# A change to a kernel

A Trainium2 kernel in Tile. Each change is traced through the code before it is run; then its result is given, and at the end why.

## The inputs

From the reference program:

~~~python
D_MODEL = 1024
BATCH = 1
SEQ = 1024
DEPTH = 1
CHUNK = 64
EPS = 1e-6
D_MIX = D_MODEL
D_A = D_MIX // 2
A_HEADS = 4
A_HEAD_DIM = D_A // A_HEADS
GMLP_BLOCK = 128
D_B = D_MIX - D_A
B_HEADS = 4
B_KEY_DIM = D_B // B_HEADS
B_VAL_DIM = D_B // B_HEADS
D_BK = B_HEADS * B_KEY_DIM
D_BV = B_HEADS * B_VAL_DIM
D_IN = 2 * D_A + 2 * D_BK + 2 * D_BV
N_GROUPS = 4
EXPERTS_PER_GROUP = 8
N_EXPERTS = N_GROUPS * EXPERTS_PER_GROUP
TOP_K_IN_GROUP = 2
D_EXPERT = D_MODEL // 2
MOE_BLOCK = 256
kernel_name = "hybrid_gmlp_hgrn2_hiermoe_block"
_drawn_inputs = setup_inputs
def setup_inputs(seed: int = 0) -> dict:
    key = jax.random.key(seed)
    ks = jax.random.split(key, 20)
    nrm = jax.random.normal
    f32 = jnp.float32
    d = D_MODEL
    return {
        "x": nrm(ks[0], (BATCH, SEQ, d), f32),
        "norm1_gain": 1.0 + 0.05 * nrm(ks[1], (DEPTH, d), f32),
        "w_in": nrm(ks[2], (DEPTH, d, D_IN), f32) * d ** -0.5,
        "gmlp_v_gain": 1.0 + 0.05 * nrm(ks[3], (DEPTH, D_A), f32),
        "gmlp_w_s": nrm(ks[4], (DEPTH, A_HEADS, GMLP_BLOCK, GMLP_BLOCK), f32) * 0.5 * GMLP_BLOCK ** -0.5,
        "gmlp_b_s": 1.0 + 0.1 * nrm(ks[5], (DEPTH, A_HEADS, GMLP_BLOCK), f32),
        "hgrn_lower_bounds": 0.1 * nrm(ks[6], (DEPTH + 1, D_BK), f32),
        "hgrn_out_gain": 1.0 + 0.05 * nrm(ks[7], (DEPTH, D_BV), f32),
        "w_out": nrm(ks[8], (DEPTH, D_MIX, d), f32) * D_MIX ** -0.5,
        "norm2_gain": 1.0 + 0.05 * nrm(ks[9], (DEPTH, d), f32),
        "w_group_router": nrm(ks[10], (DEPTH, d, N_GROUPS), f32) * d ** -0.5,
        "b_group_router": 0.01 * nrm(ks[11], (DEPTH, N_GROUPS), f32),
        "w_expert_router": nrm(ks[12], (DEPTH, d, N_EXPERTS), f32) * d ** -0.5,
        "b_expert_router": 0.01 * nrm(ks[13], (DEPTH, N_EXPERTS), f32),
        "w_gate": nrm(ks[14], (DEPTH, N_EXPERTS, d, D_EXPERT), f32) * d ** -0.5,
        "w_up": nrm(ks[15], (DEPTH, N_EXPERTS, d, D_EXPERT), f32) * d ** -0.5,
        "w_down": nrm(ks[16], (DEPTH, N_EXPERTS, D_EXPERT, d), f32) * D_EXPERT ** -0.5,
        "final_gain": 1.0 + 0.05 * nrm(ks[17], (d,), f32),
    }
def setup_inputs(seed=0):
    import zlib
    import numpy as np
    out = dict(_drawn_inputs(seed))
    spreads = {}
    factors = {'gmlp_v_gain': 3.264,
     'hgrn_lower_bounds': 4.891,
     'b_group_router': 8.0,
     'b_expert_router': 3.679}
    for name, (base, spread) in spreads.items():
        noise = np.random.default_rng([zlib.crc32(name.encode()), seed]).standard_normal(out[name].shape)
        drawn = base * np.exp(spread * noise) if base else spread * noise
        out[name] = __import__('jax').numpy.asarray(drawn.astype(out[name].dtype))
    for name, factor in factors.items():
        out[name] = (out[name] * factor).astype(out[name].dtype)
    return out
~~~

## The kernel

This version passes the check below. Parts that the changes do not touch are left out, as marked.

~~~python
from contextlib import ExitStack
import concourse.bass as bass
import concourse.tile as tile
from concourse import mybir
from concourse.bass import ds
from concourse._compat import with_exitstack
F32 = mybir.dt.float32
F32R = mybir.dt.float32r
BF16 = mybir.dt.bfloat16
I32 = mybir.dt.int32
AF = mybir.ActivationFunctionType
OP = mybir.AluOpType
AX = mybir.AxisListType
PSUM = bass.MemoryType.PSUM
DRAM = bass.MemoryType.DRAM
P = 128
S = 1024
D = 1024
KT = D // P
NT = S // P
DIN = 3072
CH = 64
H = 4
NE = 32
# ... lines 25 to 34 stand in the diff
@with_exitstack
def body(ctx, tc, x, norm1_gain, w_in, v_gain, w_s, b_s, lower, out_gain, w_out, norm2_gain,
         w_gr, b_gr, w_er, b_er, w_gate, w_up, w_down, final_gain, out):
    nc = tc.nc
    V, A, T, G = nc.vector, nc.scalar, nc.tensor, nc.gpsimd
    x2, out2 = x[0], out[0]
    w_in2, w_out2 = w_in[0], w_out[0]
    wg3, wu3, wd3 = w_gate[0], w_up[0], w_down[0]
    def bc(src, n):
        return bass.AP(tensor=src.tensor, offset=src.offset, ap=[[0, P], [1, n]])
# ... lines 45 to 51 stand in the diff
    ident = const([P, P], F32, "ident")
    V.memset(ident, 1.0)
    G.affine_select(ident, ident, pattern=[[1, P]], compare_op=OP.is_equal, fill=0.0, base=0, channel_multiplier=-1)
    upto = const([P, P], I32, "upto")
    V.memset(upto, 1)
    G.affine_select(upto, upto, pattern=[[1, P]], compare_op=OP.is_ge, fill=0, base=0, channel_multiplier=-1)
    before_f = const([P, P], F32, "before_f")
    V.memset(before_f, 1.0)
    G.affine_select(before_f, before_f, pattern=[[1, P]], compare_op=OP.is_gt, fill=0.0, base=0, channel_multiplier=-1)
    before = const([P, P], BF16, "before")
    V.tensor_copy(before, before_f)
    ones = const([P, P], BF16, "ones")
    V.memset(ones, 1.0)
    ones_f = const([P, 1], F32, "ones_f")
    V.memset(ones_f, 1.0)
    eps = const([P, 1], F32, "eps")
    V.memset(eps, EPS)
    down8 = const([P, EPG], F32, "down8")
    G.iota(down8, pattern=[[-1, EPG]], base=EPG, channel_multiplier=0, allow_small_or_imprecise_dtypes=True)
    base_row = const([P, NE], F32, "base_row")
    G.iota(base_row, pattern=[[CAP, NE]], base=0, channel_multiplier=0, allow_small_or_imprecise_dtypes=True)
    vg = const([P, 512], F32, "vg")
    nc.scalar.dma_start(vg, bc(v_gain, 512))
    og = const([P, 512], F32, "og")
    nc.scalar.dma_start(og, bc(out_gain, 512))
    bs = const([P, H, P], F32, "bs")
    nc.scalar.dma_start(bs.rearrange("p a b -> p (a b)"), bc(b_s, 512))
    wr = const([P, KT, NG + NE], F32, "wr")
    nc.scalar.dma_start(wr[:, :, 0:NG], w_gr[0].rearrange("(k p) c -> p k c", p=P))
    nc.scalar.dma_start(wr[:, :, NG:], w_er[0].rearrange("(k p) c -> p k c", p=P))
    rb = const([P, NG + NE], F32, "rb")
    nc.scalar.dma_start(rb[:, 0:NG], bc(b_gr, NG))
# ... lines 84 to 90 stand in the diff
    def bank(tag, bufs=1, dt=F32):
        return ps.tile([P, 512], dt, name=tag, tag=tag, bufs=bufs)
    wstack = ExitStack()
    wpool = wstack.enter_context(tc.tile_pool(name="wpool", bufs=9, side="left"))
    mixh = wstack.enter_context(tc.tile_pool(name="mixh", bufs=1, side="left"))
    mhi, mlo = {}, {}
    def mix_tiles(pool, k):
        mhi[k] = pool.tile([P, S], F32R, name=f"mhi{k}")
        mlo[k] = pool.tile([P, S], F32R, name=f"mlo{k}")
    for h in range(H):
        mix_tiles(mixh, 4 + h)
    n1stack = ExitStack()
    n1pool = n1stack.enter_context(tc.tile_pool(name="n1pool", bufs=1, side="right"))
    nh = n1pool.tile([P, KT, S], F32R, name="nh")
    nl = n1pool.tile([P, KT, S], F32R, name="nl")
    hst = ExitStack()
    hp = hst.enter_context(tc.tile_pool(name="hp", bufs=1, side="left"))
    g1 = hp.tile([P, D], F32, name="g1", tag="b")
    nc.scalar.dma_start(g1, bc(norm1_gain, D))
# ... lines 110 to 122 stand in the diff
    def head_src(h):
        def f(k):
            return bass.AP(tensor=w_in2.tensor, offset=w_in2.offset + k * P * DIN + 1024 + h * P,
                           ap=[[DIN, P], [512, 4], [1, P]])
        return f
    def pair_src(p):
        def f(k):
            return bass.AP(tensor=w_in2.tensor, offset=w_in2.offset + k * P * DIN + p * 256,
                           ap=[[DIN, P], [512, 2], [1, 256]])
        return f
    def rstd(ss, n, pool, name, w):
        r = pool.tile([P, w], F32, name=name)
        A.activation(r, ss, AF.Sqrt, bias=eps, scale=1.0 / n)
        V.reciprocal(r, r)
        return r
    chunk = load_chunk(head_src(0))
    for t in range(NT):
        xt = hp.tile([P, D], F32, name="xt", tag=("qe", "ke")[t % 2])
        nc.sync.dma_start(xt, rows(x2, t * P, P))
        sq = hp.tile([P, D], F32, name="n1", tag=("ki", "q")[t % 2])
        ss = hp.tile([P, 1], F32, name="ss", bufs=2)
        A.activation(sq, xt, AF.Square, accum_out=ss)
        r = rstd(ss, D, hp, "rs", 1)
        V.scalar_tensor_tensor(sq, xt, r, g1, op0=OP.mult, op1=OP.mult)
        for half in range(2):
            pt = bank("tp", 2).rearrange("p (a b) -> p a b", a=4)
            for k in range(4):
                T.transpose(pt[:, k, :], sq[:, (4 * half + k) * P:(4 * half + k + 1) * P], ident)
            hi = nh[:, 4 * half:4 * half + 4, t * P:(t + 1) * P]
            split(hi, nl[:, 4 * half:4 * half + 4, t * P:(t + 1) * P], pt)
    def mm3(acc, k, n, lh, ll, rh, rl):
        T.matmul(acc, lh, rh, start=k == 0, stop=False)
        T.matmul(acc, lh, rl, start=False, stop=False)
        T.matmul(acc, ll, rh, start=False, stop=k == n - 1)
    def proj_t(chunk, c0, half):
        acc = bank("acc", 3)
        for k in range(KT):
            hi, lo = chunk[k]
            ts = slice(512 * half, 512 * half + 512)
            mm3(acc, k, KT, hi[:, c0:c0 + P], lo[:, c0:c0 + P], nh[:, k, ts], nl[:, k, ts])
        return acc
    def proj_n(chunk, t):
        acc = bank("acc", 3)[:, :256]
        for k in range(KT):
            hi, lo = chunk[k]
# ... lines 168 to 179 stand in the diff
        V.tensor_tensor(lt[:, i], lt[:, i], lm, op=OP.subtract)
    A.activation(lt, lt, AF.Exp)
    V.tensor_tensor(lm, lt[:, 0], lt[:, 1], op=OP.add)
    V.reciprocal(lm, lm)
    lb = hp.tile([P, H], F32, name="lb")
    V.tensor_tensor(lb, lt[:, 0], lm, op=OP.mult)
    lb1 = hp.tile([P, H], F32, name="lb1")
    V.tensor_scalar(lb1, lb, -1.0, 1.0, op0=OP.mult, op1=OP.add)
    wst = const([P, H, P], F32, "wst")
    ws_n = hp.tile([P, H, P], F32, name="ws_n", tag="sq", bufs=2)
    nc.scalar.dma_start(ws_n, w_s[0].rearrange("g i j -> i g j"))
    wsp = bank("tp", 2).rearrange("p (a b) -> p a b", a=H)
    for g in range(H):
        T.transpose(wsp[:, g, :], ws_n[:, g, :], ident)
# ... lines 194 to 197 left out
    for i in range(2):
        s_t = hp.tile([P, 4, P], F32, name=f"sc{i}")
        V.memset(s_t, 0.0)
        sc.append(s_t)
    def head(h, chunk, nxt, natural_first):
        nat = hp.tile([P, NT, 2, P], F32, name="nat")
        def naturals():
            for t in range(NT):
                acc = proj_n(chunk, t)
                A.copy(nat[:, t], acc)
        if natural_first:
            naturals()
        kk = hp.tile([P, S], F32, name="kk")
        q = hp.tile([P, S], F32, name="q")
        for half in range(2):
            acc = proj_t(chunk, P, half)
            A.activation(kk[:, 512 * half:512 * half + 512], acc, AF.Sigmoid)
        for half in range(2):
            acc = proj_t(chunk, 0, half)
            qs = q[:, 512 * half:512 * half + 512]
            A.activation(qs, acc, AF.Sigmoid)
            V.tensor_tensor(qs, acc, qs, op=OP.mult)
# ... lines 220 to 222 left out
        b = hp.tile([P, S], F32, name="b")
        V.tensor_scalar(kk, kk, lb1[:, h:h + 1], lb[:, h:h + 1], op0=OP.mult, op1=OP.add)
        A.activation(b, kk, AF.Ln)
        V.tensor_scalar(kk, kk, -1.0, 1.0, op0=OP.mult, op1=OP.add)
        b8 = b.rearrange("p (c j) -> p c j", j=8)
        for j in range(1, 8):
            V.tensor_tensor(b8[:, :, j], b8[:, :, j], b8[:, :, j - 1], op=OP.add)
        tot = hp.tile([P, S // 8], F32, name="tot")
        V.tensor_copy(tot, b8[:, :, 7])
        t8 = tot.rearrange("p (c j) -> p c j", j=8)
        for j in range(1, 8):
            V.tensor_tensor(t8[:, :, j], t8[:, :, j], t8[:, :, j - 1], op=OP.add)
        b64 = b.rearrange("p (c j i) -> p c j i", j=8, i=8)
        V.tensor_tensor(b64[:, :, 1:], b64[:, :, 1:], t8[:, :, 0:7, None].to_broadcast([P, S // CH, 7, 8]), op=OP.add)
        bc64 = b.rearrange("p (c i) -> p c i", i=CH)
        b2 = b.rearrange("p (t c i) -> p t c i", c=2, i=CH)
        k2 = kk.rearrange("p (t c i) -> p t c i", c=2, i=CH)
        q2 = q.rearrange("p (t c i) -> p t c i", c=2, i=CH)
        ke = hp.tile([P, S], F32, name="ke")
        V.tensor_tensor(ke.rearrange("p (c i) -> p c i", i=CH), bc64,
                        bc64[:, :, CH // 2 - 1:CH // 2].to_broadcast([P, S // CH, CH]), op=OP.subtract)
        qe = hp.tile([P, S], F32, name="qe")
        A.activation(qe, ke, AF.Exp)
        V.tensor_tensor(qe, q, qe, op=OP.mult)
        A.activation(ke, ke, AF.Exp, scale=-1.0)
        V.tensor_tensor(ke, kk, ke, op=OP.mult)
        qo = hp.tile([P, NT, CH], F32, name="qo")
        A.activation(qo, b2[:, :, 1], AF.Exp)
        V.tensor_tensor(qo, qo, q2[:, :, 1], op=OP.mult)
        ko = hp.tile([P, NT, CH], F32, name="ko")
        V.tensor_tensor(ko, b2[:, :, 0, CH - 1:CH].to_broadcast([P, NT, CH]), b2[:, :, 0], op=OP.subtract)
        A.activation(ko, ko, AF.Exp)
        V.tensor_tensor(ko, ko, k2[:, :, 0], op=OP.mult)
# ... lines 256 to 261 left out
        V.tensor_tensor(ki, kk, ki, op=OP.mult)
# ... lines 263 to 265 left out
        V.tensor_tensor(b, q, b, op=OP.mult)
# ... lines 267 to 271 left out
        for half in range(2):
            kn = hp.tile([P, 4, P], F32, name="kn", bufs=2)
            pt = bank("tp", 2).rearrange("p (a b) -> p a b", a=4)
# ... lines 275 to 285 left out
            sm = sc[half]
            V.copy_predicated(sm, upto[:, None, :].to_broadcast([P, 4, P]), sp)
            up = bank("up").rearrange("p (a b) -> p a b", a=4)
            op = bank("op").rearrange("p (a b) -> p a b", a=4)
            for i in range(4):
                t = 4 * half + i
                vt = nat[:, t, 0]
                T.matmul(op[:, i], sm[:, i], vt, start=True, stop=state is None)
                if state is not None:
                    T.matmul(op[:, i], bt[:, t], state, start=False, stop=True)
                if t == NT - 1:
                    break
                T.matmul(up[:, i], kn[:, i], vt, start=True, stop=True)
                new = hp.tile([P, P], F32, name="state", bufs=2)
                if state is None:
                    V.tensor_copy(new, up[:, i])
                else:
                    V.scalar_tensor_tensor(new, state, dec[:, t:t + 1], up[:, i], op0=OP.mult, op1=OP.add)
                state = new
            sq = hp.tile([P, 4, P], F32, name="sq", bufs=2)
            A.activation(sq, op, AF.Square)
            ss = hp.tile([P, 4], F32, name="ss4", bufs=2)
            V.tensor_reduce(ss, sq, axis=AX.X, op=OP.add)
            r = rstd(ss, P, hp, "rs4", 4)
            for i in range(4):
                V.scalar_tensor_tensor(sq[:, i], op[:, i], r[:, i:i + 1], gs[:, 4 * half + i], op0=OP.mult, op1=OP.mult)
            pt = bank("tp", 2).rearrange("p (a b) -> p a b", a=4)
            for i in range(4):
                T.transpose(pt[:, i, :], sq[:, i], ident)
            hs = slice(512 * half, 512 * half + 512)
            split(mhi[4 + h][:, hs], mlo[4 + h][:, hs], pt.rearrange("p a b -> p (a b)"))
        return following
    for h in range(H):
        nsrc = head_src(h + 1) if h + 1 < H else pair_src(0)
        chunk = head(h, chunk, lambda: load_chunk(nsrc), h == 0)
    hst.close()
    mixg = wstack.enter_context(tc.tile_pool(name="mixg", bufs=1, side="left"))
    for g in range(H):
        mix_tiles(mixg, g)
    gst = ExitStack()
    gp = gst.enter_context(tc.tile_pool(name="gp", bufs=1, side="left"))
    def wout_src(c):
        def f(k):
            return w_out2[k * P:(k + 1) * P, c * 512:(c + 1) * 512]
        return f
    for p in range(2):
        gv = gp.tile([P, NT, 2, P], F32, name="gv")
        ss = gp.tile([P, NT * 2], F32, name="ssv")
        for t in range(NT):
            acc = proj_n(chunk, t)
            A.activation(gv[:, t], acc, AF.Gelu)
            for g in range(2):
                s_ = gp.tile([P, P], F32, name="scr", bufs=2)
                V.scalar_tensor_tensor(s_, gv[:, t, g], 1.0, gv[:, t, g], op0=OP.mult, op1=OP.mult,
                                       accum_out=ss[:, 2 * t + g:2 * t + g + 1])
        r = rstd(ss, P, gp, "rsv", NT * 2)
        for t in range(NT):
            for g in range(2):
                cc = (2 * p + g) * P
                V.scalar_tensor_tensor(gv[:, t, g], gv[:, t, g], r[:, 2 * t + g:2 * t + g + 1], vg[:, cc:cc + P],
                                       op0=OP.mult, op1=OP.mult)
        for half in range(2):
            for g in range(2):
                gg = 2 * p + g
                acc = proj_t(chunk, g * P, half)
                u = gp.tile([P, 512], F32, name="u", bufs=2)
                A.activation(u, acc, AF.Gelu)
                mp = bank("sp").rearrange("p (a b) -> p a b", a=4)
                for i in range(4):
                    T.matmul(mp[:, i], gv[:, 4 * half + i, g], wst[:, gg], start=True, stop=True)
                m = gp.tile([P, 4, P], F32, name="m", bufs=2)
                V.tensor_tensor(m, mp, bs[:, None, gg, :].to_broadcast([P, 4, P]), op=OP.add)
                V.tensor_tensor(u, u, m.rearrange("p a b -> p (a b)"), op=OP.mult)
                hs = slice(512 * half, 512 * half + 512)
                split(mhi[gg][:, hs], mlo[gg][:, hs], u)
# ... lines 361 to 424 stand in the diff
        el = small(EPG, "el")
        V.tensor_reduce(el, sel.rearrange("p g e -> p e g"), axis=AX.X, op=OP.add)
        m1, o1 = first_max(el, EPG, "a")
# ... lines 428 to 434 stand in the diff
            V.tensor_tensor(full, gob, o[:, None, :].to_broadcast([P, NG, EPG]), op=OP.mult)
# ... lines 436 to 457 stand in the diff
        V.reciprocal(w[:, 0:2], w[:, 0:2])
# ... lines 459 to 621 stand in the diff
        "w_gate", "w_up", "w_down", "final_gain"]
_OUTS = [((1, 1024, 1024), "float32")]
def kernel(**inputs):
    import numpy as _np
    import concourse.bacc as _bacc
    import concourse.tile as _tile
    from concourse import mybir as _mybir
    from concourse.bass_utils import run_bass_kernel_spmd as _run
    nc = _bacc.Bacc("TRN2", target_bir_lowering=False, num_devices=1)
    arrays, args = {}, []
    for name in _INS:
        a = _np.ascontiguousarray(inputs[name])
        arrays[f"in_{name}_dram"] = a
        args.append(nc.dram_tensor(f"in_{name}_dram", a.shape, _mybir.dt.from_np(a.dtype), kind="ExternalInput").ap())
    for i, (shape, dtype) in enumerate(_OUTS):
        dt = _mybir.dt.from_np(_np.dtype(dtype))
        args.append(nc.dram_tensor(f"out_{i}_dram", shape, dt, kind="ExternalOutput").ap())
# ... lines 639 to 642 left out
~~~

## The check

Each version is built for the chip and then run in the instruction-level simulator with its race detector on. The run must end, and the outputs must be finite and agree with the reference within bounds. A version can fail by a data race, a semaphore race, a deadlock, NaN or inf, wrong values, a read of memory that it has not written, or a refusal by the build. The simulator fills memory that was never written with NaN and refuses most reads of bytes that still belong to an earlier tile. Tile gives a tile its slot at its first write; tiles of one tag take their slots in the order in which the code first writes them, while other ready work may be reordered; a deadlock over slots is found when the kernel is built.

## Change 1, to the kernel above

~~~diff
--- before.py
+++ after.py
@@ -25,10 +25,14 @@
 NG = 4
 EPG = 8
 FE = 512
-CAP = S
 SLOTS = 128
-MAXOV = 2 * S // SLOTS
+CAP = S + SLOTS
+MAXOV = 2 * S // SLOTS + NE
 NONE = 4096
+FIXED = 3
+N256 = 2
+N128 = 11
+NRAW = 8
 EPS = 1e-6
 def rows(ap, first, n):
     return ap[first:first + n, :]
@@ -45,7 +49,7 @@
     dram = ctx.enter_context(tc.tile_pool(name="dram", bufs=1, space=DRAM))
     n2_d = dram.tile([S, D], F32, name="n2_d")
     tab_d = dram.tile([NE * CAP, 4], I32, name="tab_d")
-    y_d = dram.tile([2 * S, D], F32, name="y_d")
+    h_d = dram.tile([S, D], F32, name="h_d")
     consts = ctx.enter_context(tc.tile_pool(name="consts", bufs=1, side="left"))
     def const(shape, dt, name):
         return consts.tile(shape, dt, name=name)
@@ -84,7 +88,7 @@
     nc.scalar.dma_start(rb[:, NG:], bc(b_er, NE))
     pay = const([P, NT, 2, 4], I32, "pay")
     G.iota(pay[:, :, :, 0], pattern=[[P, NT], [0, 2]], base=0, channel_multiplier=1)
-    G.iota(pay[:, :, :, 1], pattern=[[2 * P, NT], [1, 2]], base=0, channel_multiplier=2)
+    V.memset(pay[:, :, :, 1], 0)
     V.memset(pay[:, :, :, 3], 0)
     psum = ExitStack()
     ps = psum.enter_context(tc.tile_pool(name="ps", bufs=1, space=PSUM))
@@ -110,13 +114,13 @@
     def split(hi, lo, raw):
         A.copy(hi, raw)
         V.tensor_tensor(lo, raw, hi.bitcast(F32), op=OP.subtract)
-    def load_chunk(src):
+    def load_chunk(src, pool=None):
         tiles = []
         for k in range(KT):
             r = wpool.tile([P, 512], F32, name="wraw", bufs=3)
             nc.sync.dma_start(r, src(k))
-            hi = wpool.tile([P, 512], F32R, name="whi")
-            lo = wpool.tile([P, 512], F32R, name="wlo")
+            hi = (pool or wpool).tile([P, 512], F32R, name="whi", bufs=8 if pool else 9)
+            lo = (pool or wpool).tile([P, 512], F32R, name="wlo", bufs=8 if pool else 9)
             split(hi, lo, r)
             tiles.append((hi, lo))
         return tiles
@@ -168,12 +172,16 @@
             ts = slice(P * t, P * t + P)
             mm3(acc, k, KT, nh[:, k, ts], nl[:, k, ts], hi[:, 256:512], lo[:, 256:512])
         return acc
-    l8 = hp.tile([8, P], F32, name="l8")
-    nc.scalar.dma_start(l8, lower.rearrange("l (h p) -> (l h) p", p=P))
+    l8 = hp.tile([16, P], F32, name="l8")
+    nc.scalar.dma_start(l8[0:8], lower.rearrange("l (h p) -> (l h) p", p=P))
+    nc.scalar.dma_start(l8[8:16], norm2_gain[0].rearrange("(k p) -> k p", p=P))
     lp = bank("tp", 2)
-    T.transpose(lp[:, :8], l8, ident[:8, :8])
+    T.transpose(lp[:, :16], l8, ident[:16, :16])
     lt = hp.tile([P, 2, H], F32, name="lt")
     V.tensor_copy(lt.rearrange("p a b -> p (a b)"), lp[:, :8])
+    g2c = const([P, KT], F32, "g2c")
+    V.tensor_copy(g2c, lp[:, 8:16])
+    V.tensor_tensor(wr, wr, g2c[:, :, None].to_broadcast([P, KT, NG + NE]), op=OP.mult)
     lm = hp.tile([P, H], F32, name="lm")
     V.tensor_tensor(lm, lt[:, 0], lt[:, 1], op=OP.max)
     for i in range(2):
@@ -361,64 +369,45 @@
         chunk = load_chunk(pair_src(1) if p == 0 else wout_src(0))
     gst.close()
     n1stack.close()
-    rest = ctx.enter_context(tc.tile_pool(name="rest", bufs=1, side="right"))
-    hres = []
-    for t in range(NT):
-        ht = rest.tile([P, D], F32, name=f"h{t}")
-        nc.sync.dma_start(ht, rows(x2, t * P, P))
-        hres.append(ht)
     rst = ExitStack()
-    rp = rst.enter_context(tc.tile_pool(name="rp", bufs=1, side="right"))
+    rp = rst.enter_context(tc.tile_pool(name="rp", bufs=1, side="right", reuse_waits="tile"))
     g2 = rp.tile([P, D], F32, name="g2")
     nc.scalar.dma_start(g2, bc(norm2_gain, D))
+    fill = rp.tile([P, 288], I32, name="fill")
+    V.memset(fill, NONE)
+    for i in range(NE * CAP * 4 // (P * 288)):
+        nc.gpsimd.dma_start(tab_d.rearrange("(i p r) c -> i p (r c)", p=P, r=72)[i], fill)
     korder = [4, 5, 6, 7, 0, 1, 2, 3]
-    fill = rp.tile([P, NE * CAP * 4 // P], I32, name="fill")
-    G.memset(fill, NONE)
-    pre = nc.gpsimd.dma_start(tab_d.rearrange("(p r) c -> p (r c)", p=P), fill)
-    def oproj(c, t, chunk):
-        acc = bank("acc", 3)
-        for j, k in enumerate(korder):
-            ts = slice(P * t, P * t + P)
-            hi, lo = chunk[k]
-            mm3(acc, j, KT, mhi[k][:, ts], mlo[k][:, ts], hi, lo)
-        V.tensor_tensor(hres[t][:, c * 512:(c + 1) * 512], hres[t][:, c * 512:(c + 1) * 512], acc, op=OP.add)
     asum = rp.tile([P, NE], BF16, name="asum", bufs=2)
     V.memset(asum, 0.0)
     scatters = []
-    def route(t, asum):
-        ht = hres[t]
-        n2 = rp.tile([P, D], F32, name="n2", bufs=2)
-        ss = rp.tile([P, 1], F32, name="ssr", bufs=2)
-        A.activation(n2, ht, AF.Square, accum_out=ss)
-        r = rstd(ss, D, rp, "rsr", 1)
-        V.scalar_tensor_tensor(n2, ht, r, g2, op0=OP.mult, op1=OP.mult)
-        nc.sync.dma_start(rows(n2_d, t * P, P), n2)
-        nt = rp.tile([P, KT, P], F32, name="n2t", bufs=2)
-        for half in range(2):
-            pt = bank("tp", 2).rearrange("p (a b) -> p a b", a=4)
-            for k in range(4):
-                T.transpose(pt[:, k, :], n2[:, (4 * half + k) * P:(4 * half + k + 1) * P], ident)
-            A.copy(nt[:, 4 * half:4 * half + 4], pt)
+    spacer = rp.tile([1, 1], F32, name="spacer")
+    chunk2 = load_chunk(wout_src(1), rp)
+    def oproj_mm(t, c, part, acc):
+        ts = slice(P * t, P * t + P)
+        for j in range(4 * part, 4 * part + 4):
+            k = korder[j]
+            hi, lo = (chunk, chunk2)[c][k]
+            mm3(acc, j, KT, mhi[k][:, ts], mlo[k][:, ts], hi, lo)
+    def small(w, name, dt=F32):
+        return rp.tile([P, w], dt, name=name, bufs=2)
+    def first_max(vals, n, name):
+        mx = small(1, name + "m")
+        V.tensor_reduce(mx, vals, axis=AX.X, op=OP.max)
+        oh = small(n, name + "o")
+        V.scalar_tensor_tensor(oh, vals, mx, down8[:, 0:n], op0=OP.is_equal, op1=OP.mult)
+        m2 = small(1, name + "n")
+        V.tensor_reduce(m2, oh, axis=AX.X, op=OP.max)
+        V.tensor_scalar(oh, oh, m2, None, op0=OP.is_equal)
+        return mx, oh
+    def route_logits(t, ht, hT, r):
         lg = bank("sp")[:, :NG + NE]
         for k in range(KT):
-            T.matmul(lg, nt[:, k], wr[:, k], start=k == 0, stop=k == KT - 1)
-        def small(w, name, dt=F32):
-            return rp.tile([P, w], dt, name=name, bufs=2)
+            T.matmul(lg, hT[:, k], wr[:, k], start=k == 0, stop=k == KT - 1)
         L = small(NG + NE, "L")
-        V.tensor_tensor(L, lg, rb, op=OP.add)
+        V.scalar_tensor_tensor(L, lg, r, rb, op0=OP.mult, op1=OP.add)
         gl = L[:, 0:NG]
-        def first_max(vals, n, name):
-            mx = small(1, name + "m")
-            V.tensor_reduce(mx, vals, axis=AX.X, op=OP.max)
-            oh = small(n, name + "o")
-            V.scalar_tensor_tensor(oh, vals, mx, down8[:, 0:n], op0=OP.is_equal, op1=OP.mult)
-            m2 = small(1, name + "n")
-            V.tensor_reduce(m2, oh, axis=AX.X, op=OP.max)
-            V.tensor_scalar(oh, oh, m2, None, op0=OP.is_equal)
-            return mx, oh
         gm, goh = first_max(gl, NG, "g")
-        ex = small(NG + 1, "ex")
-        V.tensor_scalar(ex[:, 0:NG], gl, gm, None, op0=OP.subtract)
         sel = rp.tile([P, NG, EPG], F32, name="sel", bufs=2)
         gob = goh[:, :, None].to_broadcast([P, NG, EPG])
         V.tensor_tensor(sel, L[:, NG:].rearrange("p (g e) -> p g e", g=NG), gob, op=OP.mult)
@@ -428,7 +417,10 @@
         el2 = small(EPG, "el2")
         V.scalar_tensor_tensor(el2, o1, -3.0e38, el, op0=OP.mult, op1=OP.add)
         m2, o2 = first_max(el2, EPG, "b")
+        ex = small(NG + 1, "ex")
+        V.tensor_scalar(ex[:, 0:NG], gl, gm, None, op0=OP.subtract)
         V.tensor_tensor(ex[:, NG:NG + 1], m2, m1, op=OP.subtract)
+        A.activation(ex, ex, AF.Exp)
         oh = []
         for i, o in enumerate((o1, o2)):
             full = rp.tile([P, NG, EPG], F32, name=f"full{i}", bufs=2)
@@ -436,22 +428,13 @@
             oh.append(full.rearrange("p g e -> p (g e)"))
         at = small(NE, "at", BF16)
         V.tensor_tensor(at, oh[0], oh[1], op=OP.add)
+        return ex, oh, at
+    def route_rank(t, asum, ex, oh, at):
         rk = bank("up")[:, :NE]
         T.matmul(rk, before, at, start=True, stop=False)
         T.matmul(rk, ones, asum, start=False, stop=True)
         new = rp.tile([P, NE], BF16, name="asum", bufs=2)
         V.tensor_tensor(new, asum, at, op=OP.add)
-        row = small(NE, "row")
-        V.tensor_tensor(row, rk, base_row, op=OP.add)
-        idx = []
-        for i in range(2):
-            scr = small(NE, "scr2")
-            rf = small(1, f"rf{i}")
-            V.scalar_tensor_tensor(scr, oh[i], 1.0, row, op0=OP.mult, op1=OP.mult, accum_out=rf)
-            ri = small(1, f"ri{i}", I32)
-            V.tensor_copy(ri, rf)
-            idx.append(ri)
-        A.activation(ex, ex, AF.Exp)
         w = small(4, "w")
         V.tensor_reduce(w[:, 0:1], ex[:, 0:NG], axis=AX.X, op=OP.add)
         V.tensor_scalar(w[:, 1:2], ex[:, NG:NG + 1], 1.0, None, op0=OP.add)
@@ -459,163 +442,341 @@
         pf = pay.bitcast(F32)
         V.tensor_tensor(pf[:, t, 0, 2:3], w[:, 0:1], w[:, 1:2], op=OP.mult)
         V.tensor_tensor(pf[:, t, 1, 2:3], pf[:, t, 0, 2:3], ex[:, NG:NG + 1], op=OP.mult)
+        row = small(NE, "row")
+        V.tensor_tensor(row, rk, base_row, op=OP.add)
         for i in range(2):
+            scr = small(NE, "scr2")
+            rf = small(1, f"rf{i}")
+            V.scalar_tensor_tensor(scr, oh[i], 1.0, row, op0=OP.mult, op1=OP.mult, accum_out=rf)
+            ri = small(1, f"ri{i}", I32)
+            V.tensor_copy(ri, rf)
+            G.memset(spacer, 0.0)
             st = nc.gpsimd.indirect_dma_start(
-                out=tab_d[:, :], out_offset=bass.IndirectOffsetOnAxis(ap=idx[i][:, :1], axis=0),
+                out=tab_d[:, :], out_offset=bass.IndirectOffsetOnAxis(ap=ri[:, :1], axis=0),
                 in_=pay[:, t, i, :], in_offset=None)
             for other in scatters:
                 tc.declare_no_dep(st.ins, other.ins, reason="every row is written once")
             scatters.append(st)
         return new
-    for t in range(NT):
-        oproj(0, t, chunk)
-    chunk = load_chunk(wout_src(1))
-    for t in range(NT):
-        oproj(1, t, chunk)
-        asum = route(t, asum)
+    man = ExitStack()
+    man.enter_context(tc.manual_schedule())
+    st8 = {}
+    def tile_h(t):
+        ht = rp.tile([P, D], F32, name="ht", bufs=3)
+        nc.scalar.dma_start(ht, rows(x2, t * P, P))
+        return ht
+    def post(t, ht):
+        n2 = rp.tile([P, D], F32, name="n2", bufs=2)
+        ss = rp.tile([P, 1], F32, name="ssr", bufs=2)
+        A.activation(n2, ht, AF.Square, accum_out=ss)
+        r = rstd(ss, D, rp, "rsr", 1)
+        return n2, r
+    def transposes(t, ht):
+        hT = rp.tile([P, KT, P], F32, name="hT", bufs=2)
+        for half in range(2):
+            pt = bank("tp", 2).rearrange("p (a b) -> p a b", a=4)
+            for k in range(4):
+                T.transpose(pt[:, k, :], ht[:, (4 * half + k) * P:(4 * half + k + 1) * P], ident)
+            A.copy(hT[:, 4 * half:4 * half + 4], pt)
+        return hT
+    hts = {0: tile_h(0), 1: tile_h(1)}
+    for t in range(NT + 1):
+        if t + 2 < NT:
+            hts[t + 2] = tile_h(t + 2)
+        if t < NT:
+            acc0 = bank("acc", 3)
+            oproj_mm(t, 0, 0, acc0)
+        if t > 0:
+            hT = transposes(t - 1, hts[t - 1])
+        if t < NT:
+            oproj_mm(t, 0, 1, acc0)
+            V.tensor_tensor(hts[t][:, 0:512], hts[t][:, 0:512], acc0, op=OP.add)
+        if t > 0:
+            n2, r = st8[t - 1]
+            rt = route_logits(t - 1, hts[t - 1], hT, r)
+        if t < NT:
+            acc1 = bank("acc", 3)
+            oproj_mm(t, 1, 0, acc1)
+            oproj_mm(t, 1, 1, acc1)
+        if t > 0:
+            asum = route_rank(t - 1, asum, *rt)
+        if t < NT:
+            V.tensor_tensor(hts[t][:, 512:], hts[t][:, 512:], acc1, op=OP.add)
+            st8[t] = post(t, hts[t])
+            n2, r = st8[t]
+            V.scalar_tensor_tensor(n2, hts[t], r, g2, op0=OP.mult, op1=OP.mult)
+            nc.gpsimd.dma_start(rows(n2_d, t * P, P), n2)
+            nc.gpsimd.dma_start(rows(h_d, t * P, P), hts[t])
+    def col(w, name, dt=F32):
+        return const([NE, w], dt, name)
     cp = bank("sp")
-    T.matmul(cp[:NE, 0:1], asum, ones[:, 0:1], start=True, stop=True)
-    cnt = const([NE, 1], I32, "cnt")
-    nb = const([NE, 1], F32, "nb")
-    V.tensor_scalar(cnt, cp[:NE, 0:1], -1.0, None, op0=OP.add)
-    V.tensor_single_scalar(cnt, cnt, 7, op=OP.arith_shift_right)
-    V.tensor_scalar(nb, cnt, 0.0, None, op0=OP.max)
+    T.matmul(cp[:NE, 0:NE], ones[:, 0:NE], asum, start=True, stop=True)
+    T.matmul(cp[:NE, 64:65], asum, ones[:, 0:1], start=True, stop=True)
+    ecol = col(1, "ecol")
+    erow = col(NE, "erow")
+    jj = col(MAXOV, "jj")
+    key, keyr, frow, fcol = col(1, "key"), col(NE, "keyr"), col(NE, "frow"), col(1, "fcol")
+    G.iota(ecol, pattern=[[0, 1]], base=0, channel_multiplier=1, allow_small_or_imprecise_dtypes=True)
+    G.iota(erow, pattern=[[1, NE]], base=0, channel_multiplier=0, allow_small_or_imprecise_dtypes=True)
+    G.iota(jj, pattern=[[1, MAXOV]], base=0, channel_multiplier=0, allow_small_or_imprecise_dtypes=True)
+    for src, f in ((ecol, fcol), (erow, frow)):
+        V.tensor_scalar(f, src, float(FIXED), 65536.0, op0=OP.is_lt, op1=OP.mult)
+        V.tensor_tensor(f, f, src, op=OP.subtract)
+    V.scalar_tensor_tensor(key, cp[:NE, 64:65], 32.0, fcol, op0=OP.mult, op1=OP.add)
+    V.scalar_tensor_tensor(keyr, cp[:NE, 0:NE], 32.0, frow, op0=OP.mult, op1=OP.add)
+    fx = col(1, "fx")
+    fxr = col(NE, "fxr")
+    V.tensor_scalar(fx, ecol, float(FIXED), -32.0, op0=OP.is_lt, op1=OP.mult)
+    V.tensor_scalar(fxr, erow, float(FIXED), -32.0, op0=OP.is_lt, op1=OP.mult)
+    V.scalar_tensor_tensor(key, cp[:NE, 64:65], fx, key, op0=OP.mult, op1=OP.add)
+    V.tensor_tensor(fxr, cp[:NE, 0:NE], fxr, op=OP.mult)
+    V.tensor_tensor(keyr, keyr, fxr, op=OP.add)
+    pos = col(1, "pos")
+    gt = col(NE, "gt")
+    V.tensor_scalar(gt, keyr, key, None, op0=OP.is_gt)
+    V.tensor_reduce(pos, gt, axis=AX.X, op=OP.add)
+    poh = col(NE, "poh")
+    V.tensor_scalar(poh, erow, pos, None, op0=OP.is_equal)
+    op_ = bank("op")
+    T.matmul(op_[:1, 0:NE], ecol, poh, start=True, stop=True)
+    ordi = const([1, NE], I32, "ordi")
+    V.tensor_copy(ordi, op_[:1, 0:NE])
+    cap = col(1, "cap")
+    c2 = col(1, "c2")
+    V.tensor_scalar(cap, pos, float(FIXED + N256 + N128), 64.0, op0=OP.is_lt, op1=OP.mult)
+    V.tensor_scalar(c2, pos, float(FIXED + N256), 128.0, op0=OP.is_lt, op1=OP.mult)
+    V.tensor_tensor(cap, cap, c2, op=OP.add)
+    V.tensor_scalar(c2, pos, float(FIXED), -128.0, op0=OP.is_lt, op1=OP.mult)
+    V.tensor_tensor(cap, cap, c2, op=OP.add)
+    V.tensor_scalar(cap, cap, 64.0, None, op0=OP.add)
+    nbi = col(1, "nbi", I32)
+    nb = col(1, "nb")
+    V.tensor_tensor(nb, cp[:NE, 64:65], cap, op=OP.subtract)
+    V.tensor_scalar(nbi, nb, float(SLOTS - 1), 0.0, op0=OP.add, op1=OP.max)
+    V.tensor_single_scalar(nbi, nbi, 7, op=OP.arith_shift_right)
+    V.tensor_copy(nb, nbi)
     pp = bank("up")
     T.matmul(pp[:NE, 0:1], before_f[:NE, :NE], nb, start=True, stop=True)
-    lo = const([NE, 2], F32, "lo")
+    lo = col(2, "lo")
     V.tensor_copy(lo[:, 0:1], pp[:NE, 0:1])
     V.tensor_tensor(lo[:, 1:2], lo[:, 0:1], nb, op=OP.add)
-    jj = const([NE, MAXOV], F32, "jj")
-    G.iota(jj, pattern=[[1, MAXOV]], base=0, channel_multiplier=0, allow_small_or_imprecise_dtypes=True)
-    ecol = const([NE, 1], F32, "ecol")
-    G.iota(ecol, pattern=[[0, 1]], base=0, channel_multiplier=1, allow_small_or_imprecise_dtypes=True)
-    ind = const([NE, MAXOV], F32, "ind")
-    tm = const([NE, MAXOV], F32, "tm")
+    ind = col(MAXOV, "ind")
+    tm = col(MAXOV, "tm")
     V.tensor_scalar(ind, jj, lo[:, 0:1], None, op0=OP.is_ge)
     V.tensor_scalar(tm, jj, lo[:, 1:2], None, op0=OP.is_lt)
     V.tensor_tensor(ind, ind, tm, op=OP.mult)
-    V.tensor_scalar(tm, jj, lo[:, 0:1], None, op0=OP.subtract)
-    er = const([NE, 1], F32, "er")
-    V.tensor_scalar(er, ecol, float(CAP), float(SLOTS), op0=OP.mult, op1=OP.add)
-    V.tensor_scalar(tm, tm, float(SLOTS), er, op0=OP.mult, op1=OP.add)
-    V.tensor_tensor(tm, tm, ind, op=OP.mult)
+    V.tensor_scalar(tm, jj, lo[:, 0:1], float(SLOTS), op0=OP.subtract, op1=OP.mult)
+    er = col(1, "er")
+    V.scalar_tensor_tensor(er, ecol, float(CAP), cap, op0=OP.mult, op1=OP.add)
+    V.scalar_tensor_tensor(tm, tm, er, ind, op0=OP.add, op1=OP.mult)
     ovp = bank("op")
     T.matmul(ovp[:1, 0:MAXOV], ecol, ind, start=True, stop=True)
-    T.matmul(ovp[:1, 32:32 + MAXOV], ones_f[:NE], tm, start=True, stop=True)
-    T.matmul(ovp[:1, 64:65], ones_f[:NE], nb, start=True, stop=True)
-    ovi = const([1, 65], I32, "ovi")
+    T.matmul(ovp[:1, 64:64 + MAXOV], ones_f[:NE], tm, start=True, stop=True)
+    T.matmul(ovp[:1, 128:129], ones_f[:NE], nb, start=True, stop=True)
+    ovi = const([1, 129], I32, "ovi")
     V.memset(ovi, 0)
     V.tensor_copy(ovi[:, 0:MAXOV], ovp[:1, 0:MAXOV])
-    V.tensor_copy(ovi[:, 32:32 + MAXOV], ovp[:1, 32:32 + MAXOV])
-    V.tensor_copy(ovi[:, 64:65], ovp[:1, 64:65])
+    V.tensor_copy(ovi[:, 64:64 + MAXOV], ovp[:1, 64:64 + MAXOV])
+    V.tensor_copy(ovi[:, 128:129], ovp[:1, 128:129])
     rst.close()
     wstack.close()
     psum.close()
     est = ExitStack()
     ep = est.enter_context(tc.tile_pool(name="ep", bufs=1, side="left", reuse_waits="tile"))
-    eps_ = est.enter_context(tc.tile_pool(name="eps", bufs=1, space=PSUM, reuse_waits="tile"))
+    ps2 = est.enter_context(tc.tile_pool(name="ps2", bufs=1, space=PSUM, reuse_waits="tile"))
     xgs = []
-    for i in range(2):
+    for i in range(4):
         xt = ep.tile([P, D], F32, name=f"xg{i}")
         V.memset(xt, 0.0)
         xgs.append(xt)
-    yscat = []
-    def granule(src):
-        r = ep.tile([P, 2048], F32, name="eraw", bufs=9)
-        nc.sync.dma_start(r, src)
-        parts = []
-        for c in range(2):
-            hi = ep.tile([P, 1024], F32R, name="ehi", bufs=4)
-            lo = ep.tile([P, 1024], F32R, name="elo", bufs=4)
-            split(hi, lo, r[:, 1024 * c:1024 * c + 1024])
-            parts.append((hi, lo))
-        return parts
-    def expert(n, row0, wgs, wus, wds, in_loop=False):
-        sl = ep.tile([P, 4], I32, name="sl", bufs=3)
-        nc.gpsimd.dma_start(sl, row0)
-        xg = xgs[n % 2]
-        nc.gpsimd.indirect_dma_start(
-            out=xg, out_offset=None, in_=n2_d[:, :],
-            in_offset=bass.IndirectOffsetOnAxis(ap=sl[:, 0:1], axis=0), bounds_check=S - 1, oob_is_err=False)
-        xh = ep.tile([P, KT, P], F32R, name="xh", bufs=2)
-        xl = ep.tile([P, KT, P], F32R, name="xl", bufs=2)
-        xv = xg.rearrange("p (c k) -> p k c", k=KT)
-        for half in range(2):
-            pt = eps_.tile([P, 4, P], F32, name="xt", bufs=2)
+    nblk = [0]
+    SP, POOL = mybir.EngineType.SP, mybir.EngineType.Pool
+    def acc2():
+        return ps2.tile([P, 512], F32, name="acc2", bufs=6)
+    def tp2():
+        return ps2.tile([P, 4, P], F32, name="tp2", bufs=2)
+    def slots(st, row, m):
+        sl = ep.tile([P, 4], I32, name="sl", bufs=8)
+        nc.sync.dma_start(sl[:m], tab_d[row, :])
+        st["sl"].append((sl, m))
+    def gather(st):
+        for sl, m in st["sl"]:
+            xg = xgs[nblk[0] % 4]
+            nblk[0] += 1
+            nc.gpsimd.indirect_dma_start(
+                out=xg[:m], out_offset=None, in_=n2_d[:, :],
+                in_offset=bass.IndirectOffsetOnAxis(ap=sl[:m, 0:1], axis=0), bounds_check=S - 1, oob_is_err=False)
+            st["xg"].append(xg)
+    def xT(st):
+        for (sl, m), xg in zip(st["sl"], st["xg"]):
+            xh = ep.tile([P, KT, P], F32R, name="xh", bufs=4)
+            xl = ep.tile([P, KT, P], F32R, name="xl", bufs=4)
+            xv = xg.rearrange("p (c k) -> p k c", k=KT)
+            for half in range(2):
+                pt = tp2()
+                for k in range(4):
+                    T.transpose(pt[:, k, :m], xv[:m, 4 * half + k, :], ident[:m, :m])
+                hs = slice(4 * half, 4 * half + 4)
+                split(xh[:, hs, :m], xl[:, hs, :m], pt[:, :, :m])
+            st["x"].append((xh, xl))
+    def hT_(st):
+        for (sl, m), hh in zip(st["sl"], st["h"]):
+            hv = hh.rearrange("p (c k) -> p k c", k=4)
+            pt = tp2()
             for k in range(4):
-                T.transpose(pt[:, k, :], xv[:, 4 * half + k, :], ident)
-            hs = slice(4 * half, 4 * half + 4)
-            split(xh[:, hs], xl[:, hs], pt)
-        def project(src, name):
-            acc = eps_.tile([P, FE], F32, name=name, tag=name, bufs=1)
-            w3 = src.rearrange("(p k) f -> p k f", k=KT)
-            for half in range(2):
-                parts = granule(w3[:, 4 * half:4 * half + 4, :].rearrange("p k f -> p (k f)"))
-                for k in range(4):
-                    kk = 4 * half + k
-                    hi, lo = parts[k // 2]
-                    fs = slice((k % 2) * FE, (k % 2 + 1) * FE)
-                    mm3(acc, kk, KT, xh[:, kk], xl[:, kk], hi[:, fs], lo[:, fs])
-            return acc
-        ga = project(wgs, "ga")
-        hh = ep.tile([P, FE], F32, name="hh", bufs=2)
-        A.activation(hh, ga, AF.Silu)
-        ua = project(wus, "ua")
-        V.tensor_tensor(hh, ua, hh, op=OP.mult)
-        hv = hh.rearrange("p (c k) -> p k c", k=4)
-        pt = eps_.tile([P, 4, P], F32, name="htp", bufs=1)
-        for k in range(4):
-            T.transpose(pt[:, k, :], hv[:, k, :], ident)
-        hhi = ep.tile([P, 4, P], F32R, name="hhi", bufs=2)
-        hlo = ep.tile([P, 4, P], F32R, name="hlo", bufs=2)
-        split(hhi, hlo, pt)
-        ya = [eps_.tile([P, 512], F32, name=f"ya{c}") for c in range(2)]
-        w3 = wds.rearrange("(p k) d -> p k d", k=4)
-        for half in range(2):
-            parts = granule(w3[:, 2 * half:2 * half + 2, :].rearrange("p k d -> p (k d)"))
-            for k in range(2):
-                kk = 2 * half + k
-                hi, lo = parts[k]
+                T.transpose(pt[:, k, :m], hv[:m, k, :], ident[:m, :m])
+            hhi = ep.tile([P, 4, P], F32R, name="hhi", bufs=3)
+            hlo = ep.tile([P, 4, P], F32R, name="hlo", bufs=3)
+            split(hhi[:, :, :m], hlo[:, :, :m], pt[:, :, :m])
+            st["hT"].append((hhi, hlo))
+    def w_ap(w, e, k):
+        src = w[e] if isinstance(e, int) else w[ds(e, 1)].rearrange("o r c -> (o r) c")
+        return src.rearrange("(p k) c -> p (k c)", k=k)
+    def raw(st, which, half):
+        w, k = ((wg3, 8), (wu3, 8), (wd3, 4))[which]
+        r = ep.tile([P, 2048], F32, name="eraw", bufs=NRAW)
+        nc.sync.dma_start(r, w_ap(w, st["e"], k)[:, 2048 * half:2048 * half + 2048])
+        return r
+    def esplit(r, c):
+        hi = ep.tile([P, 1024], F32R, name="ehi", bufs=4)
+        lo = ep.tile([P, 1024], F32R, name="elo", bufs=4)
+        split(hi, lo, r[:, 1024 * c:1024 * c + 1024])
+        return hi, lo
+    def unit_mm(st, which, q, hi, lo):
+        if q == 0:
+            n = 2 if which == 2 else 1
+            st["acc"][which] = [[acc2() for _ in range(n)] for _ in st["sl"]]
+        for b, (sl, m) in enumerate(st["sl"]):
+            acc = st["acc"][which][b]
+            if which < 2:
+                xh, xl = st["x"][b]
+                for k in range(2):
+                    kk = 2 * q + k
+                    fs = slice(k * FE, (k + 1) * FE)
+                    mm3(acc[0][:m], kk, KT, xh[:, kk, :m], xl[:, kk, :m], hi[:, fs], lo[:, fs])
+            else:
+                hhi, hlo = st["hT"][b]
                 for c in range(2):
                     cs = slice(c * 512, c * 512 + 512)
-                    mm3(ya[c], kk, 4, hhi[:, kk], hlo[:, kk], hi[:, cs], lo[:, cs])
-        y = ep.tile([P, D], F32, name="y", bufs=2)
-        wt = sl.bitcast(F32)[:, 2:3]
-        for c in range(2):
-            A.mul(y[:, c * 512:(c + 1) * 512], ya[c], wt)
-        st = nc.gpsimd.indirect_dma_start(
-            out=y_d[:, :], out_offset=bass.IndirectOffsetOnAxis(ap=sl[:, 1:2], axis=0),
-            in_=y, in_offset=None, bounds_check=2 * S - 1, oob_is_err=False)
-        if not in_loop:
-            for other in yscat:
-                tc.declare_no_dep(st.ins, other.ins, reason="every row is written once")
-            yscat.append(st)
-    for e in range(NE):
-        expert(e, tab_d[e * CAP:e * CAP + SLOTS, :], wg3[e], wu3[e], wd3[e])
-    n_ov = nc.values_load(ovi[:, 64:65], min_val=0, max_val=MAXOV)
+                    mm3(acc[c][:m], q, 4, hhi[:, q, :m], hlo[:, q, :m], hi[:, cs], lo[:, cs])
+    def unit_post(st, which, q):
+        if q < 3:
+            return
+        for b, (sl, m) in enumerate(st["sl"]):
+            acc = st["acc"][which][b]
+            if which == 0:
+                hh = ep.tile([P, FE], F32, name="hh", bufs=3)
+                A.activation(hh[:m], acc[0][:m], AF.Silu)
+                st["h"].append(hh)
+            elif which == 1:
+                hh = st["h"][b]
+                V.tensor_tensor(hh[:m], acc[0][:m], hh[:m], op=OP.mult)
+            else:
+                y = ep.tile([P, D], F32, name="y", bufs=2)
+                wt = sl.bitcast(F32)[:m, 2:3]
+                for c in range(2):
+                    A.mul(y[:m, c * 512:(c + 1) * 512], acc[c][:m], wt)
+                nc.gpsimd.indirect_dma_start(
+                    out=h_d[:, :], out_offset=bass.IndirectOffsetOnAxis(ap=sl[:m, 0:1], axis=0),
+                    in_=y[:m], in_offset=None, bounds_check=S - 1, oob_is_err=False, compute_op=OP.add)
+    def new_step(e):
+        return dict(e=e, sl=[], xg=[], x=[], h=[], hT=[], acc={})
+    steps = []
+    for s_ in range(NE):
+        cap_ = SLOTS if s_ < FIXED else 256 if s_ < FIXED + N256 else 128 if s_ < FIXED + N256 + N128 else 64
+        steps.append((s_, [(o, min(SLOTS, cap_ - o)) for o in range(0, cap_, SLOTS)]))
+    sts = {}
+    def start_step(s_):
+        n, blocks = steps[s_]
+        if s_ < FIXED:
+            e, base = s_, s_ * CAP
+        else:
+            e = nc.values_load(ordi[:, s_:s_ + 1], engines=[SP], min_val=0, max_val=NE - 1)
+            base = e * CAP
+        st = sts[s_] = new_step(e)
+        for o, m in blocks:
+            slots(st, slice(base + o, base + o + m) if s_ < FIXED else ds(base + o, m), m)
+    units = []
+    for s_ in range(NE + 1):
+        if s_ < NE:
+            units += [("G", s_, 0, q) for q in range(2)]
+        if s_ > 0:
+            units += [("hT", s_ - 1)]
+        if s_ < NE:
+            units += [("G", s_, 0, q) for q in range(2, 4)]
+        if s_ > 0:
+            units += [("D", s_ - 1, 2, q) for q in range(4)]
+        if s_ + 1 < NE:
+            units += [("xT", s_ + 1)]
+        if s_ < NE:
+            units += [("U", s_, 1, q) for q in range(4)]
+    wunits = [u for u in units if len(u) == 4]
+    raws, splits = {}, {}
+    LOADS, SPLITS = 2 * NRAW, 3
+    def ensure(i, ahead_split):
+        for j in range(i, min(i + LOADS, len(wunits))):
+            _, s_, which, q = wunits[j]
+            if j not in raws:
+                if s_ not in sts:
+                    start_step(s_)
+                if q % 2 == 0:
+                    raws[j] = raw(sts[s_], which, q // 2)
+                else:
+                    raws[j] = raws[j - 1]
+        for j in range(i, min(i + SPLITS + 1, len(wunits))):
+            if j not in splits:
+                splits[j] = esplit(raws[j], wunits[j][3] % 2)
+    ensure(0, 0)
+    gather(sts[0])
+    xT(sts[0])
+    i = 0
+    for u in units:
+        if u[0] == "hT":
+            hT_(sts[u[1]])
+        elif u[0] == "xT":
+            xT(sts[u[1]])
+        else:
+            ensure(i, 0)
+            _, s_, which, q = u
+            if which == 0 and q == 0 and s_ + 1 < NE:
+                if s_ + 1 not in sts:
+                    start_step(s_ + 1)
+                gather(sts[s_ + 1])
+            unit_mm(sts[s_], which, q, *splits[i])
+            unit_post(sts[s_], which, q)
+            i += 1
+    man.close()
+    n_ov = nc.values_load(ovi[:, 128:129], min_val=0, max_val=MAXOV)
     with tc.For_i(0, n_ov, 1) as j:
-        e = nc.values_load(ovi[:, ds(j, 1)], engines=[mybir.EngineType.SP], min_val=0, max_val=NE - 1)
-        r0 = nc.values_load(ovi[:, ds(j + 32, 1)], engines=[mybir.EngineType.Pool], min_val=0, max_val=NE * CAP - SLOTS)
-        def pick(w):
-            return w[ds(e, 1)].rearrange("o r c -> (o r) c")
-        expert(0, tab_d[ds(r0, SLOTS), :], pick(wg3), pick(wu3), pick(wd3), in_loop=True)
+        e = nc.values_load(ovi[:, ds(j, 1)], engines=[SP], min_val=0, max_val=NE - 1)
+        r0 = nc.values_load(ovi[:, ds(j + 64, 1)], engines=[SP], min_val=0, max_val=NE * CAP - SLOTS)
+        st = new_step(e)
+        slots(st, ds(r0, SLOTS), SLOTS)
+        nblk[0] = 0
+        gather(st)
+        xT(st)
+        for which in range(3):
+            if which == 2:
+                hT_(st)
+            for q in range(4):
+                if q % 2 == 0:
+                    r = raw(st, which, q // 2)
+                unit_mm(st, which, q, *esplit(r, q % 2))
+                unit_post(st, which, q)
     est.close()
     fst = ExitStack()
-    fp = fst.enter_context(tc.tile_pool(name="fp", bufs=3, side="left"))
+    fp = fst.enter_context(tc.tile_pool(name="fp", bufs=4, side="left"))
     fg = fp.tile([P, D], F32, name="fg", bufs=1)
     nc.scalar.dma_start(fg, bc(final_gain, D))
-    yv = y_d.rearrange("(t p k) d -> t p (k d)", p=P, k=2)
     for t in range(NT):
-        yt = fp.tile([P, 2 * D], F32, name="yt")
-        nc.sync.dma_start(yt, yv[t])
-        V.tensor_tensor(yt[:, :D], yt[:, :D], yt[:, D:], op=OP.add)
-        V.tensor_tensor(yt[:, :D], yt[:, :D], hres[t], op=OP.add)
+        yt = fp.tile([P, D], F32, name="yt")
+        nc.sync.dma_start(yt, rows(h_d, t * P, P))
         ss = fp.tile([P, 1], F32, name="fss")
-        A.activation(yt[:, D:], yt[:, :D], AF.Square, accum_out=ss)
+        ot = fp.tile([P, D], F32, name="ot")
+        A.activation(ot, yt, AF.Square, accum_out=ss)
         r = rstd(ss, D, fp, "frs", 1)
-        ot = fp.tile([P, D], F32, name="ot")
-        V.scalar_tensor_tensor(ot, yt[:, :D], r, fg, op0=OP.mult, op1=OP.mult)
-        nc.sync.dma_start(rows(out2, t * P, P), ot)
+        V.scalar_tensor_tensor(ot, yt, r, fg, op0=OP.mult, op1=OP.mult)
+        nc.scalar.dma_start(rows(out2, t * P, P), ot)
     fst.close()
 _INS = ["x", "norm1_gain", "w_in", "gmlp_v_gain", "gmlp_w_s", "gmlp_b_s", "hgrn_lower_bounds", "hgrn_out_gain",
         "w_out", "norm2_gain", "w_group_router", "b_group_router", "w_expert_router", "b_expert_router",
~~~

### Trace

1. Hunks in the diff's order.
- Constants: `CAP = S + SLOTS` = 1152, `MAXOV` = 48, new `FIXED`, `N256`, `N128`, `NRAW`.
- DRAM: `y_d` becomes `h_d` [1024, 1024]; `tab_d` grows to 36864 rows.
- `pay` column 1 becomes zero.
- `load_chunk` gains a pool argument.
- `l8` grows to 16 rows, adds `g2c`, and scales `wr` in place.
- Routing is rewritten under `manual_schedule`, with `ht` in 3 buffers.
- Experts are ranked into `ordi`, with capacities 128, 256, 128 and 64, and overflow in `ovi`.
- The expert phase is a software pipeline that accumulates into `h_d`; the tail reads `h_d`.

2. Does the fill cover `tab_d`? 32·1152·4 = 147456 words, and 128·288 = 36864, so `range` gives 4 trips. The view `"(i p r) c -> i p (r c)"` with p=128, r=72 gives 9216 rows per trip, and 4·9216 = 36864. Every row is NONE before the scatters. The scatters drop only their mutual dependencies, so they stay behind the fills.

3. Is `g2c` right? Rows 8 to 15 of `l8` hold `norm2_gain` as (k p). After the transpose, `lp[:, 8:16]` has column k and partition p, the layout of `wr` ("(k p) c -> p k c"). Logits are r·(h·(g2·wr)) + rb, from `V.scalar_tensor_tensor(L, lg, r, rb, ...)`. The algebra agrees with normalising first. Both DMAs write disjoint partitions of `l8` before the transpose reads all 16.

4. Routing slots. `ht` has `bufs=3`. At t=0 tiles 0, 1 and 2 are loaded. At t=1 `tile_h(3)` needs the slot of tile 0, yet `hT = transposes(t - 1, hts[t - 1])` reads tile 0 later in the code. Can this lock?
The load sits on the ACT queue and waits for tile 0's readers: Square (ACT, earlier), n2 (V, earlier), the `h_d` DMA (earlier) and the transposes (PE). PE first does `oproj_mm(1, 0, 0, acc0)`, with a third `acc` slot, then eight transposes into two `tp` slots. Those slots were freed by work ahead of the load on ACT or V. PE therefore needs nothing behind the blocked load.
At t=2 the `tp` slots are freed by the `A.copy` pair of t=1, ahead of `tile_h(4)` on ACT. `acc0(2)` takes the slot of `acc0(0)`, freed by V. At t=5 `tile_h(7)` waits for tile 4 in the same way; later trips load nothing.
With order kept per engine this does not lock. Were slots handed out in one order over all engines, it would. The printed lines do not show which rule `manual_schedule` follows, so this stays open as a risk.

5. Other routing tags: `rsr` has 1 buffer and `n2` has 2, and `r` of t-1 is read before `post(t)`. `hT` has 2. `asum` has 2, and the old one is last read by the trip that writes the new one. `lg`, `rk` and the later `cp`, `pp`, `op_`, `ovp` use one bank per tag, each drained before its next use; `cp` is alone on "sp" afterwards.

6. Ranking. `cp[:NE, 0:NE]` holds the counts in each row and column 64 holds them per partition. The second `start=True` in that bank clears flags, not data, as the Trainium skill's PSUM page says, and neither group accumulates further. For e<3 the key is 65536 - e, because `fx` removes 32·count; otherwise it is 32·count - e. All are distinct integers exact in fp32. So `pos` is a permutation with pos = e for 0, 1, 2, matching `e, base = s_, s_ * CAP`. `ordi[s]` sums `ecol` against a one-hot and lies in 0..31.

7. Capacities: pos<3 gives 64+128-128+64 = 128; 3 and 4 give 256; 5 to 15 give 128; the rest 64. The step list's `cap_` is the same. Overflow is max(count-cap+127, 0)>>7. Blocks end below count+128 ≤ 1152 = CAP, so none crosses into the next expert. Their number is at most 16+32 = 48. `ovi` columns 0:48, 64:112 and 128 fit in 129, and all are zeroed first.

8. Expert pipeline, weights. Twelve units per step; every group has four, so unit parity equals q parity. `ensure(0)` loads 8 raws for units 0 to 15 and splits 0 to 3. `ensure(1)` adds the raw for unit 16 in the slot of raw 0, whose units 0 and 1 are already split. In the middle, at odd i, raw i+15 replaces that of units i-1 and i, both split by `ensure(i - 1)`. Split i+3 takes the slot of split i-1, whose matmuls are already written. The end only shrinks the window.

9. Other rings. `xh`: at `xT(s+1)` step s still needs its blocks for U, at most 2+2 = 4 slots. `hh`: `hT` of s-1 precedes the Silu of s, at most 2 live of 3. `acc2`: G two, D four, U two over 6 slots; U takes G's banks, read by the Silu before. PSUM is 6+2 = 8 banks. `sl`: `start_step(s+2)` comes at the second U unit of s; five or fewer are live of 8. `xgs` rotates over 4, and the tile gathered into was transposed earlier. No cycle among these.

10. Layout and unwritten bytes. Raw columns are (k c): gate q covers k = 2q and 2q+1; down q covers k = q. These match `xv` and `hv`. All writes and reads use `:m`. `xgs` is zeroed, so skipped NONE rows leave finite data, and their scatter is out of bounds and dropped.

11. Accumulating into `h_d`. The Trainium skill's DMA page says an accumulating DMA must wait for earlier access to the same bytes, and indices must be unique in one DMA. A block holds one expert's tokens, each once. No `declare_no_dep` touches `h_d`, so Tile orders every add behind the row writes and the other adds; the loop's back edge orders the overflow. The tail reads `h_d` after them.

12. Space. `ep`: 16 (xg) + 32 (xh, xl) + 12 + 64 (raws) + 32 (splits) + 6 + 8 = 170 KiB plus constants of about 15, below 208. The routing phase is near 120 left and 66 right. Constants grow by about 2 KiB while `hp` is open; its total has lines left out and cannot be formed.

13. Weighing: arithmetic, rings and DRAM ordering close. The riskiest access is the `ht` load ahead of the transposes of the tile it replaces, closed by PE needing nothing behind the blocked load. A build deadlock there is the main alternative, then a refusal for space. The forecast is a pass.

Verdict before the run: it passes the check (chance of passing: 66 in 100).

### Result

The version passed the check.

## Why change 1 passed

A near version deadlocked:

~~~text
DeadlockException: Deadlock detected!
Tile xh_5561 (needed by I-5568, InstTensorCopy from kernel.py::115) is waiting for a slot of tag 'xh' (without tag= or offset=, a tile's tag is its name) of pool 'ep' (bufs=3); all of that tag's slots are held by xh_5312, xh_5328, xh_5545.
Tile eraw_5641 (needed by I-5642, InstDMACopy from kernel.py::638) is waiting for a slot of tag 'eraw' (without tag= or offset=, a tile's tag is its name) of pool 'ep' (bufs=8); all of that tag's slots are held by eraw_5294, eraw_5369, eraw_5391, eraw_5428, eraw_5471, eraw_5505, eraw_5527, eraw_5607.
If the tiles on a line above must be live at the same time, raise bufs= for their tag or give some of them another tag.
[cut]
~~~

From that version to this one:

~~~diff
--- before.py
+++ after.py
@@ -610,6 +610,6 @@
     def xT(st):
         for (sl, m), xg in zip(st["sl"], st["xg"]):
-            xh = ep.tile([P, KT, P], F32R, name="xh", bufs=3)
-            xl = ep.tile([P, KT, P], F32R, name="xl", bufs=3)
+            xh = ep.tile([P, KT, P], F32R, name="xh", bufs=4)
+            xl = ep.tile([P, KT, P], F32R, name="xl", bufs=4)
             xv = xg.rearrange("p (c k) -> p k c", k=KT)
             for half in range(2):
~~~

The place that could most easily break is the `xh`/`xl` ring. `N256 = 2` with `FIXED = 3` gives steps 3 and 4 two blocks each. In `units`, `("xT", s_ + 1)` stands before the `("U", s_, 1, q)` units, which still read step s's `xh`. When step 4 is transposed, 2+2 = 4 `xh` tiles are live, and `name="xh", bufs=4` holds them.

The near version differs only in `bufs=3`. Its message has one `xh` tile waiting in the copy of `split`, with three held: likely step 3's two and step 4's first (the message does not name steps). Step 3's pair is freed by its fourth U unit. `SPLITS = 3` means that the last D unit has split only U units 0 to 2; the split for U unit 3 is written after `xT`, so its `A.copy` stands on ACT behind the blocked copy. That is a cycle. The `eraw` line likely follows, since raws are freed by splits.

The rule, tiles of a tag take slots in written order and a full tag waits, comes from the message and the stated check; no printed line states that each engine keeps the code's order under `manual_schedule`, but the message fits that order.

On a chip. No chip run of this version is shown, and a pass in the simulator leaves that open.

The trace in hindsight. Step 9 decided it: "at most 2+2 = 4 slots" is exactly the count that the near version lacked. Step 13 named another risk, the `ht` load, as greatest.

Step 4 is false in "`acc0(2)` takes the slot of `acc0(0)`". Over three slots the written order is acc0(0), acc1(0), acc0(1), acc1(1), acc0(2); the fifth follows acc1(0), and acc1(1) follows acc0(0). acc1(0) is drained by V in trip 0, so the conclusion stands.

The pass settles step 4's open doubt about `manual_schedule`: the `ht` ring built without a lock. It also settles step 12's space, whose `hp` total rested on left-out lines.

To carry over. When a software pipeline under a manual schedule prepares the next step before the current step's last reads, add the tiles of the two largest neighbouring steps and compare with `bufs`. Then check whether the last reader needs work written behind the waiting write on the same engine.
